# A change to a kernel

A Trainium2 kernel in Tile. Each change is traced through the code before it is run; then its result is given, and at the end why.

## The inputs

From the reference program:

~~~python
D_MODEL = 1024
BATCH = 1
SEQ = 256
DEPTH = 1
DEC_BATCH = 1
DEC_SEQ = 2048
PAST_LEN = 512
GRID_W = 64
EXPAND = 2
D_MIX = EXPAND * D_MODEL
D_SSD = D_MIX // 2
D_CONF = D_MIX - D_SSD
SSD_HEAD_DIM = 64
SSD_HEADS = D_SSD // SSD_HEAD_DIM
SSD_GROUPS = 2
HEADS_PER_GROUP = SSD_HEADS // SSD_GROUPS
D_STATE = 128
SSD_CONV_W = 5
SSD_CONV_CH = D_SSD + 2 * SSD_GROUPS * D_STATE
CHUNK = 128
N_DIR = 2
CONF_CONV_W = 31
EPS = 1e-6
I_Z = D_SSD
I_XBC = I_Z + SSD_CONV_CH
I_DT = I_XBC + N_DIR * SSD_HEADS
I_GA = I_DT + D_CONF
I_GB = I_GA + D_CONF
IN_COLS = I_GB + D_CONF
kernel_name = "hybrid_ssd_conformer_diffusion_step"
_drawn_inputs = setup_inputs
def setup_inputs(seed: int = 0) -> dict:
    key = jax.random.key(seed)
    ks = jax.random.split(key, 24)
    f32 = jnp.float32
    nrm = lambda k, shape, s: jax.random.normal(k, shape, f32) * s
    dt0 = jnp.exp(jax.random.uniform(ks[12], (DEPTH, N_DIR, SSD_HEADS), f32,
                                     np.log(1e-3).astype(np.float32), np.log(1e-1).astype(np.float32)))
    return {
        "x_prompt": nrm(ks[0], (BATCH, SEQ, D_MODEL), 1.0),
        "x_sample": nrm(ks[1], (DEC_BATCH, DEC_SEQ, D_MODEL), 1.0),
        "state_ssd": nrm(ks[2], (DEC_BATCH, DEPTH, N_DIR, SSD_HEADS, SSD_HEAD_DIM, D_STATE), 0.1),
        "c": nrm(ks[3], (DEC_BATCH, D_MODEL), 1.0),
        "c_ctx": nrm(ks[4], (D_MODEL,), 1.0),
        "w_mod": nrm(ks[5], (DEPTH, D_MODEL, 3 * D_MODEL), 0.2 * D_MODEL ** -0.5),
        "b_mod": nrm(ks[6], (DEPTH, 3 * D_MODEL), 0.02),
        "g_pre": 1.0 + nrm(ks[7], (DEPTH, D_MODEL), 0.1),
        "g_post": 1.0 + nrm(ks[8], (DEPTH, D_MODEL), 0.1),
        "w_in": nrm(ks[9], (DEPTH, D_MODEL, IN_COLS), D_MODEL ** -0.5),
        "ssd_conv_w": nrm(ks[10], (DEPTH, SSD_CONV_W, SSD_CONV_CH), SSD_CONV_W ** -0.5),
        "ssd_conv_b": nrm(ks[11], (DEPTH, SSD_CONV_CH), 0.01),
        "ssd_a_log": jnp.log(jax.random.uniform(ks[13], (DEPTH, N_DIR, SSD_HEADS), f32, 1.0, 16.0)),
        "ssd_dt_bias": dt0 + jnp.log(-jnp.expm1(-dt0)),
        "ssd_d": 1.0 + nrm(ks[14], (DEPTH, SSD_HEADS), 0.1),
        "ssd_norm_g": 1.0 + nrm(ks[15], (DEPTH, D_SSD), 0.1),
        "conf_conv_w": nrm(ks[16], (DEPTH, CONF_CONV_W, D_CONF), CONF_CONV_W ** -0.5),
        "conf_conv_b": nrm(ks[17], (DEPTH, D_CONF), 0.01),
        "conf_ln_g": 1.0 + nrm(ks[18], (DEPTH, D_CONF), 0.1),
        "conf_ln_b": nrm(ks[19], (DEPTH, D_CONF), 0.01),
        "w_out": nrm(ks[20], (DEPTH, D_MIX, D_MODEL), D_MIX ** -0.5),
    }
def setup_inputs(seed=0):
    import zlib
    import numpy as np
    out = dict(_drawn_inputs(seed))
    spreads = {}
    factors = {'state_ssd': 8.0,
     'g_post': 5.111,
     'ssd_conv_b': 3.146,
     'ssd_d': 7.882,
     'ssd_norm_g': 5.106,
     'conf_conv_b': 8.0,
     'conf_ln_g': 8.0,
     'conf_ln_b': 64.0}
    for name, (base, spread) in spreads.items():
        noise = np.random.default_rng([zlib.crc32(name.encode()), seed]).standard_normal(out[name].shape)
        drawn = base * np.exp(spread * noise) if base else spread * noise
        out[name] = __import__('jax').numpy.asarray(drawn.astype(out[name].dtype))
    for name, factor in factors.items():
        out[name] = (out[name] * factor).astype(out[name].dtype)
    return out
~~~

## The kernel

This version passes the check below. Parts that the changes do not touch are left out, as marked.

~~~python
from contextlib import ExitStack
import concourse.bass as bass
import concourse.tile as tile
from concourse import mybir
from concourse.masks import make_identity
from concourse._compat import with_exitstack
F32 = mybir.dt.float32
F32R = mybir.dt.float32r
BF16 = mybir.dt.bfloat16
AF = mybir.ActivationFunctionType
ALU = mybir.AluOpType
MUL, ADD, SUB, MAX, MIN = ALU.mult, ALU.add, ALU.subtract, ALU.max, ALU.min
PSUM = bass.MemoryType.PSUM
DRAM = bass.MemoryType.DRAM
P = 128
D = 1024
KT = D // P
NH = 16
HD = 64
NT = 18
# ... lines 21 to 36 stand in the diff
NCOL = 392
NEG = -1.0e30
LN_FLOOR = 2.0611536181902037e-09
def merge(a, na, b, nb):
    steps, x, y = [], 0, 0
    for _ in range(na + nb):
        if y * na >= x * nb and x < na or y >= nb:
            steps.append(a)
            x += 1
        else:
            steps.append(b)
            y += 1
    return steps
def take(gen, n):
    for _ in range(n):
        yield next(gen, None)
@with_exitstack
def backbone_kernel(ctx, tc, xa, xt_in, cols, rows, wconv, conf_b, gp_row, bg_row, state0, w_mod, w_dt, w_in, w_out,
                    y_ctx, y_lat, new_state):
    nc = tc.nc
    V, S, G, T, DMA = nc.vector, nc.scalar, nc.gpsimd, nc.tensor, nc.sync
    const = ctx.enter_context(tc.tile_pool(name="const", bufs=1))
    psp = ctx.enter_context(tc.tile_pool(name="psum", bufs=1, space=PSUM))
    drp = ctx.enter_context(tc.tile_pool(name="dram", bufs=1, space=DRAM))
    def bank(tag, name):
        return psp.tile([P, 512], F32, tag=tag, name=name, bufs=3 if tag == "mm" else 5)
    def dram(name, shape):
# ... lines 64 to 85 stand in the diff
    cv = const.tile([P, NCOL], F32, name="cv")
    DMA.dma_start(cv, cols)
    nhalf = const.tile([P, 1], F32, name="nhalf")
    G.memset(nhalf, -0.5)
    ones = const.tile([P, P], F32, name="ones")
    G.memset(ones, 1.0)
    eTb = const.tile([P, NT, NH], F32, name="eTb")
    S1 = const.tile([P, 2, KT], F32, name="S1")
    SH = const.tile([P, 2, KT], F32, name="SH")
    lnq = const.tile([P, 4, KT], F32, name="lnq")
# ... lines 96 to 100 left out
    bh = lambda t: t.unsqueeze(2).to_broadcast([P, 8, HD])
    def rstd_of(pool, ms, name):
        r = pool.tile([P, 1], F32, tag="rstd", name=name, bufs=4)
# ... lines 104 to 110 stand in the diff
            DMA.dma_start(dst[j * HD:(j + 1) * HD], src.partition_broadcast(HD))
    def state_out(d, Ssrc, pool, tag, bufs):
        for g in range(2):
            ps = bank("ss", f"so{d}{g}")
            for c in range(4):
                T.transpose(ps[:, c * P:(c + 1) * P], Ssrc[g][:, c * P:(c + 1) * P], ident)
            so = pool.tile([P, 512], F32, tag=tag, name=f"son{d}{g}", bufs=bufs)
            S.copy(so, ps)
            DMA.dma_start(new_state[d, g * 8:(g + 1) * 8].rearrange("(c h) p n -> (h p) c n", h=2),
                          so.rearrange("p (c n) -> p c n", n=P))
    def state_in(d, Sdst, st):
        DMA.dma_start(st, state0[d].rearrange("(c h) p n -> (h p) c n", h=2))
        for g in range(2):
            ps = bank("ss", f"si{d}{g}")
            for c in range(4):
                T.transpose(ps[:, c * P:(c + 1) * P], st[:, 4 * g + c, :], ident)
            S.copy(Sdst[g], ps)
# ... lines 128 to 135 stand in the diff
    pa = ph_a.enter_context(tc.tile_pool(name="pa", bufs=1))
# ... lines 137 to 143 stand in the diff
        return cp.tile([P, 1284], F32, tag="c5", name=name, bufs=5)
    rw = pa.tile([P, 64], F32, name="rw")
    dcol = pa.tile([P, 8], F32, name="dcol")
    nega = pa.tile([P, 32], F32, name="nega")
    cwh = pa.tile([P, 72], F32, name="cwh")
    V.tensor_scalar(cwh, cv[:, 0:72], 0.5, None, MUL)
# ... lines 150 to 156 stand in the diff
    Sf = [pa.tile([P, 512], F32, name=f"Sf{g}") for g in range(2)]
    sc = pa.tile([P, 2, 8], F32, name="sc")
    csl = cv[:, C_C:C_C + 16].rearrange("p (a k) -> p a k", k=8)
    S.activation(sc, csl, AF.Tanh, scale=0.5)
    V.tensor_scalar(sc, sc, 0.5, 0.5, MUL, ADD)
# ... lines 162 to 184 stand in the diff
                         start=(k == 0), stop=(k == KT - 1))
            yield
        mc = bank("ss", f"mc{h}")
        mr = slab(f"mr{h}")
        for s in range(4):
            (V.tensor_copy if s % 2 else S.copy)(mr[0:2, s * 256:(s + 1) * 256], mp[32 * s:32 * s + 2, 0:256])
# ... lines 191 to 194 left out
        ks = slice(4 * h, 4 * h + 4)
        bc4 = lambda c: cv[:, c + 4 * h:c + 4 * h + 4].unsqueeze(1).to_broadcast([P, 2, 4])
        V.scalar_tensor_tensor(S1[:, :, ks], m[:, 1], 1.0, bc4(C_BSC), ADD, ADD)
        V.tensor_tensor(S1[:, :, ks], S1[:, :, ks], bc4(C_GPRE), MUL)
# ... lines 199 to 226 stand in the diff
                S.activation(xt, xt, AF.Square, accum_out=ms)
                V.tensor_scalar(ms, ms, 1.0 / D, EPS, MUL, ADD)
# ... lines 229 to 235 stand in the diff
            t = ts.pop(k)
            q = k % 4
            T.matmul(pd[q * 32:(q + 1) * 32, :BN], wdt[:, k, :], t, start=(k < 4), stop=(k >= 4))
# ... lines 239 to 267 stand in the diff
        wl = wp.tile([P, KT, P], F32R, tag="wl", name=f"wl{c0}_{len(wcols)}", bufs=3)
        wh = wp.tile([P, KT, P], F32R, tag="wh", name=f"wh{c0}_{len(wcols)}", bufs=3)
        for u in range(2):
            ks = slice(4 * u, 4 * u + 4)
            wr = wp.tile([P, 4, P], F32, tag="wr", name=f"wr{c0}_{len(wcols)}{u}", bufs=2)
            t = WCOL.index(c0)
            DMA.dma_start(wr.rearrange("p k n -> p (k n)"), w_in[t * P:(t + 1) * P, u * 512:(u + 1) * 512])
            S.copy(wh[:, ks, :], wr)
            G.tensor_tensor(wl[:, ks, :], wr, wh[:, ks, :].bitcast(F32), SUB)
        return wh, wl
    wcols = []
    for half in range(2):
        wcols += [XBC0 + ct * P for ct in range(NCT)]
        for j in range(8):
            wcols += [GB0 + j * P, GA0 + j * P]
        wcols += [Z0 + j * P for j in range(8)] + [GS0 + j * P for j in range(8)]
    wq = []
    def next_w():
        while len(wq) < 3 and wcols:
            wq.append(load_w(wcols.pop(0)))
        return wq.pop(0)
# ... lines 289 to 308 stand in the diff
        S.activation(e, e, AF.Exp, scale=-1.0)
        yield
        V.tensor_scalar(s, e, 2.0, None, ADD)
        V.reciprocal(s, s)
        V.tensor_tensor(s, s, e, MUL)
        V.tensor_tensor(s2, s, s, MUL)
        V.tensor_scalar(q, s2, 1.0 / 15.0, None, MUL)
        for m in (13, 11, 9, 7, 5, 3):
            V.scalar_tensor_tensor(q, q, 1.0 / m, s2, ADD, MUL)
# ... lines 318 to 328 left out
        pc = bank("ss", f"pc{half}")
        pt = bank("ss", f"pt{half}")
        tri = pa.tile([P, 512], F32, tag="sb", name=f"tri{half}", bufs=1)[:, 0:2 * P].rearrange("p (d l) -> p d l", d=2)
        for d in range(2):
            sg = 1 - 2 * d
            G.affine_select(tri[:, d, :], ones, pattern=[[sg, P]], compare_op=ALU.is_ge, fill=0.0, base=0,
# ... lines 335 to 338 left out
        T.matmul(pt[:, 0:n * 32], ones, la, start=True, stop=True)
# ... lines 340 to 343 left out
        V.tensor_copy(tot, pt[:, 0:n * 32].rearrange("p (i h) -> p i h", h=32))
        V.tensor_tensor(ld, ld, lc, SUB)
        V.tensor_tensor(e, ld, tot, ADD)
        S.activation(e, e, AF.Exp)
# ... lines 348 to 355 stand in the diff
            lr = ev(f"lr{half}{a}")
            V.tensor_copy(lr[:w, 0:P], pl[:w, 0:P])
            S.activation(lr[:w, P:2 * P], pl[:w, 0:P], AF.Exp)
            DMA.dma_start(LT[half][a * P:a * P + w, :], lr[:w, 0:P])
            DMA.dma_start(EL[half][a * P:a * P + w, :], lr[:w, P:2 * P])
        yield
    def xbc_unit(half, ct, hb, tails):
        w = next_w()
        raw = slab(f"raw{half}_{ct}")
        if half == 0:
            G.memset(raw[:, 0:2], 0.0)
# ... lines 367 to 382 stand in the diff
        a = slab(f"cva{half}_{ct}")
# ... lines 384 to 390 stand in the diff
        yield
        S.activation(raw[:, :n], a[:, :n], AF.Tanh)
        yield
        V.scalar_tensor_tensor(a[:, :n], raw[:, :n], 1.0, a[:, :n], ADD, MUL)
        DMA.dma_start(XB[half][ct * P:(ct + 1) * P, :], a[:, :n])
        yield
    def xbc_phase(half, first, hb, prep, tails, dtp):
        def tail_step():
            if tails and next(tails[0], 0) == 0:
# ... lines 400 to 406 stand in the diff
                    s += 1
# ... lines 408 to 416 stand in the diff
            next(u, None)
        tail_step()
# ... lines 419 to 427 stand in the diff
            next(dtp, None)
        for _ in dtp:
            pass
# ... lines 431 to 455 stand in the diff
            wg = big(f"wg{k}")
            DMA.dma_start(wg, w_mod[k * P:(k + 1) * P, 2 * D:3 * D])
            for a in range(2):
                if k == 0:
                    V.tensor_scalar(acc[a][:, :D], wg, sc[:, a, 0:1], None, MUL)
                else:
                    V.scalar_tensor_tensor(acc[a][:, :D], wg, sc[:, a, k:k + 1], acc[a][:, :D], MUL, ADD)
            yield
        br = [slab("bgr0")[0:1, :D], slab("bgr1")[0:1, :D]]
        DMA.dma_start(br[0], bg_row)
        DMA.dma_start(br[1], gp_row)
        for a in range(2):
            for n in range(2):
                ps = bank("ss", f"gp{a}{n}")
                cs = slice(n * 512, (n + 1) * 512)
                T.matmul(ps[0:1, :], ones[:, 0:1], acc[a][:, cs], start=True, stop=True)
                o = big(f"gr{a}{n}")[0:1, :512]
                V.tensor_tensor(o, ps[0:1, :], br[0][:, cs], ADD)
# ... lines 474 to 476 left out
    def ctx_conv(j):
        g = big(f"cg{j}")
        G.memset(g[:, 0:15], 0.0)
        G.memset(g[:, 271:286], 0.0)
# ... lines 481 to 489 left out
        ps = bank("ss", f"cps{j}")
        for t in range(2):
            T.transpose(ps[:, t * P:(t + 1) * P], acc[:, t * P:(t + 1) * P], ident)
        o = g[:, 768:1024]
        S.mul(o, ps[:, :256], 0.5)
# ... lines 495 to 497 left out
    def lat_conv(j, lp, kbuf):
        cbb = lp.tile([P, HD], F32, tag="cbb", name=f"cbb{j}", bufs=2)
        for h in range(2):
            c0 = j * P + h * 64
            DMA.dma_start(cbb[h * 64:(h + 1) * 64], conf_b[c0:c0 + 64].partition_broadcast(64))
# ... lines 503 to 510 left out
        def expand(u):
            kt = kbuf[u % 2]
            for c4 in range(4):
                rs = slice(c4 * 32, (c4 + 1) * 32)
                src = kd[rs].rearrange("p r (h u q) -> u p h q r", h=2, u=4)[u]
                for h in range(2):
                    eng = S.copy if c4 % 2 else V.tensor_copy
# ... lines 518 to 522 left out
        for u in range(4):
            kt = kbuf[u % 2]
            ps = bank("ss", f"cp{j}_{u}")
            for q in range(4):
                for h in range(2):
                    T.matmul(ps[h * 64:(h + 1) * 64, q * P:(q + 1) * P], x[:, h * 16 + u * 4 + q, :], kt[:, h * 4 + q, :],
# ... lines 529 to 532 left out
            V.scalar_tensor_tensor(vt[:, ::-1, u * 16:(u + 1) * 16].rearrange("p r c -> p c r"),
                                   ps.rearrange("p (c r) -> p c r", r=32), 0.5,
                                   cbb[:, u * 16:(u + 1) * 16].unsqueeze(2).to_broadcast([P, 16, 32]), MUL, ADD)
        for h in range(2):
            c0 = j * P + h * 64
# ... lines 538 to 544 stand in the diff
        DMA.dma_start(bc, xb_slice(i, 8, 4))
        el = None
        if i != 0:
            el = pa.tile([P, 8, P], F32, tag="el", name=f"el{i}", bufs=1)
        E = {}
        def load_lb(g, hq):
            for d in range(2):
                lb = pa.tile([P, 4, P], F32, tag=f"lb{d}", name=f"lb{i}{g}{hq}{d}", bufs=4)
                r0 = il * 32 + d * NH + g * 8 + hq * 4
                DMA.dma_start(lb.rearrange("p h l -> p (h l)"),
                              LT[half][r0:r0 + 4, :].rearrange("h l -> (h l)").partition_broadcast(P))
                E[g, hq, d] = lb
        def mask(g, hq):
            if i != 0:
                q = 4 * g + 2 * hq
                for j in range(2):
                    rs = slice(j * HD, (j + 1) * HD)
                    S.activation(el[rs, q:q + 2, :], E[g, hq, 0][rs, j::2, :], AF.Exp)
            for d in range(2):
                sg = 1 - 2 * d
                G.affine_select(E[g, hq, d], E[g, hq, d], pattern=[[0, 4], [sg, P]], compare_op=ALU.is_ge, fill=NEG,
                                base=0, channel_multiplier=-sg)
        def decay(g, hq):
            for d in range(2):
                lb = E[g, hq, d]
                c = d * NH + g * 8 + hq * 4
                for h in range(4):
                    S.activation(lb[:, h, :], lb[:, h, :], AF.Exp, bias=WB[:, i, c + h:c + h + 1])
# ... lines 573 to 576 left out
        xt, px, py, pst, po = {}, {}, {}, {}, {}
        def x_in(g):
            px[g] = bank("ss", f"px{i}{g}")
            for c in range(4):
                T.transpose(px[g][:, c * P:(c + 1) * P], xT[:, 4 * g + c, :], ident)
        def x_out(g):
            xt[g] = pa.tile([P, 512], F32, tag="xt", name=f"xt{i}{g}", bufs=2)
# ... lines 584 to 602 left out
        def off(g):
# ... lines 604 to 632 left out
        def close(g):
            y = yg[g]
            V.tensor_tensor(y, y, py[g].rearrange("p (q l) -> p q l", l=P), ADD)
            if i != 0:
                G.tensor_tensor(y, y, po[g], ADD)
            DMA.dma_start(YP[i][:, g * 512:(g + 1) * 512], y.rearrange("p q l -> p (q l)"))
# ... lines 639 to 700 left out
        close(1)
        yield
        if i == NCTX - 1:
            state_out(0, Sf, pa, "yo", 1)
            state_in(0, Sf, big("sti0").rearrange("p (q n) -> p q n", n=P))
            yield
    def scan(tiles):
        gens = [pass_a(i) for i in tiles]
        live, t = [], 0
        while gens or live:
            if gens and t % 6 == 0:
                live.append(gens.pop(0))
            for g in list(live):
                if next(g, 0) == 0:
                    live.remove(g)
            t += 1
            yield
    def interleave(blocks, side, n):
        done = 0
        total = len(side)
        for a, _ in enumerate(blocks):
            want = min(total, -(-total * (a + 1) // n))
            while done < want:
                next(side[done], None)
                done += 1
        while done < total:
            next(side[done], None)
            done += 1
# ... lines 729 to 731 left out
    def run(gen):
        for _ in gen:
            pass
# ... lines 735 to 743 stand in the diff
    run(modulation(0))
    DMA.dma_start(wdt.rearrange("p k n -> p (k n)"), w_dt)
    for _ in range(4):
        next(prep)
        next(mod)
    next(mod)
    for _ in range(4):
        next(first[0])
        next(first[1])
        next(mod)
    next(prep)
    for _ in range(4):
        next(prep, None)
        next(first[0])
        next(first[1])
    run(prep)
    DMA.dma_start(rw, rows[0:64].partition_broadcast(P))
    for j in range(2):
        DMA.dma_start(dcol[j * HD:(j + 1) * HD],
# ... lines 763 to 776 stand in the diff
                if b > 0:
                    s += 1
                    if s % 2 == 0:
                        next(prep, None)
# ... lines 781 to 791 stand in the diff
    for u in range(2):
# ... lines 793 to 802 stand in the diff
    ph_a.close()
    ph_1 = ExitStack()
    wo1 = ph_1.enter_context(tc.tile_pool(name="wo1", bufs=1))
    p0 = ph_1.enter_context(tc.tile_pool(name="p0", bufs=1))
    WH, WL = {}, {}
    def load_wo(k, pool):
        wl = pool.tile([P, D], F32R, name=f"wol{k}", tag=f"wol{k}")
        wh = pool.tile([P, D], F32R, name=f"woh{k}", tag=f"woh{k}")
        wr = p0.tile([P, D], F32, tag=("yh", "yl")[k % 2], name=f"wst{k}", bufs=2)
        DMA.dma_start(wr, w_out[k * P:(k + 1) * P, :])
        if k < 8:
            g = cv[:, C_NORMG + k:C_NORMG + k + 1]
            S.activation(wh, wr, AF.Copy, scale=g)
            V.scalar_tensor_tensor(wl, wr, g, wh.bitcast(F32), MUL, SUB)
        else:
            S.copy(wh, wr)
            (G if k in (8, 10, 12, 14) else V).tensor_tensor(wl, wr, wh.bitcast(F32), SUB)
        WH[k], WL[k] = wh, wl
# ... lines 821 to 824 left out
    def ssd_pre(i, first):
        ct = p0.tile([P, 2, P], F32, tag="ct", name=f"ct{i}", bufs=1)
        DMA.dma_start(ct, xb_slice(i, 10, 2))
# ... lines 828 to 830 left out
        DMA.dma_start(z, chan_slice(ZS, i))
        if not first:
            el = p1.tile([P, 8, P], F32, tag="el", name=f"elb{i}", bufs=1)
            decay_rows(el, i, 1)
        for g in range(2):
            gs = slice(4 * g, 4 * g + 4)
            st = p1.tile([P, 512], F32, tag="st", name=f"stl{i}{g}", bufs=1)
            DMA.dma_start(st, ST[i][:, g * 512:(g + 1) * 512])
            if not first:
                po = bank("ss", f"qo{i}{g}")
                for q in range(4):
                    T.matmul(po[:, q * P:(q + 1) * P], Sb[g][:, q * P:(q + 1) * P], ct[:, g, :], start=True, stop=True)
                V.tensor_tensor(el[:, gs, :], el[:, gs, :], y8(po), MUL)
                V.tensor_tensor(y[:, gs, :], y[:, gs, :], el[:, gs, :], ADD)
                G.tensor_tensor(b3(Sb[g]), b3(Sb[g]), bh(eTb[:, i, g * 8:(g + 1) * 8]), MUL)
                G.tensor_tensor(Sb[g], Sb[g], st, ADD)
# ... lines 847 to 850 left out
        G.tensor_tensor(z[:, 0:4, :], z[:, 0:4, :], z[:, 4:8, :], ADD)
        G.tensor_tensor(z[:, 0:2, :], z[:, 0:2, :], z[:, 2:4, :], ADD)
        G.tensor_tensor(z[:, 0, :], z[:, 0, :], z[:, 1, :], ADD)
        return y, z
    def ssd_norm(i, yz):
        y, z = yz
        pm = bank("ss", f"pm{i}")
        T.matmul(pm[:, 0:1], z[:, 0, :], ones[:, 0:1], start=True, stop=True)
        ms = p1.tile([P, 1], F32, tag="ms", name=f"yms{i}", bufs=2)
        V.tensor_scalar(ms, pm[:, 0:1], 1.0 / D, 4.0 * EPS, MUL, ADD)
        r = rstd_of(p1, ms, f"yr{i}")
        return y, r, pm
    def ssd_scale(i, yrp):
        y, r, pm = yrp
        T.matmul(pm[:, P:2 * P], r.to_broadcast([P, P]), ident, start=True, stop=True)
        V.tensor_tensor(y, y, pm[:, P:2 * P].unsqueeze(1).to_broadcast([P, 8, P]), MUL)
        return ssd_hl(i, y)
    def ssd_hl(i, y):
        yh = p0.tile([P, 8, P], F32R, tag="yh", name=f"yh{i}", bufs=2)
        yl = p0.tile([P, 8, P], F32R, tag="yl", name=f"yl{i}", bufs=2)
        S.copy(yh, y)
        V.tensor_tensor(yl, y, yh.bitcast(F32), SUB)
# ... lines 873 to 879 stand in the diff
    gg = {}
    def load_gg(a):
        t = p3.tile([P, D], F32, tag="gg", name=f"gg{a}", bufs=1)
        DMA.dma_start(t, GGD[a].partition_broadcast(P))
        gg[a] = t
    def conf_pre(i):
        n = p2.tile([P, D], F32, tag="cn", name=f"cn{i}", bufs=1)
        DMA.dma_start(n, CVC[i * P:(i + 1) * P, :] if i < 2 else CVL[(i - 2) * P:(i - 1) * P, :])
        bs = p2.tile([P, 12], F32, tag="bs", name=f"bs{i}", bufs=2)
        for h in range(2):
            V.bn_stats(bs[:, 6 * h:6 * h + 6], n[:, h * 512:(h + 1) * 512])
        mv = p2.tile([P, 2], F32, tag="mv", name=f"mv{i}", bufs=2)
        V.bn_aggr(mv, bs)
        V.tensor_scalar(mv[:, 1:2], mv[:, 1:2], EPS, None, ADD)
        r = rstd_of(p2, mv[:, 1:2], f"cr{i}")
        V.tensor_scalar(n, n, mv[:, 0:1], r, SUB, MUL)
        return n
    def conf_act(i, n):
        gs = p2.tile([P, 8, P], F32, tag="gs", name=f"gsl{i}", bufs=1)
        DMA.dma_start(gs, chan_slice(GS, i))
        v = p2.tile([P, 8, P], F32, tag="v", name=f"v{i}", bufs=1)
        for g in range(2):
            ps = bank("ss", f"ct{i}{g}")
            th = p2.tile([P, 4, P], F32, tag="th", name=f"th{i}{g}", bufs=1)
            for c in range(4):
                k = 4 * g + c
                T.transpose(ps[:, c * P:(c + 1) * P], n[:, k * P:(k + 1) * P], ident)
            for c in range(4):
                k = 4 * g + c
                pc = ps[:, c * P:(c + 1) * P]
                S.activation(th[:, c, :], pc, AF.Tanh, bias=lnq[:, 1, k:k + 1], scale=lnq[:, 0, k:k + 1])
                if k % 2:
                    S.activation(v[:, k, :], pc, AF.Identity, bias=lnq[:, 3, k:k + 1], scale=lnq[:, 2, k:k + 1])
                else:
                    V.tensor_scalar(v[:, k, :], pc, lnq[:, 2, k:k + 1], lnq[:, 3, k:k + 1], MUL, ADD)
            o = slice(4 * g, 4 * g + 4)
            V.scalar_tensor_tensor(v[:, o, :], th, 1.0, v[:, o, :], ADD, MUL)
            V.tensor_tensor(v[:, o, :], v[:, o, :], gs[:, o, :], MUL)
        return v
    def conf_hl(i, v):
        ph = p2.tile([P, 8, P], F32R, tag="ph", name=f"ph{i}", bufs=1)
        pl = p2.tile([P, 8, P], F32R, tag="pl", name=f"pl{i}", bufs=1)
        S.copy(ph, v)
        V.tensor_tensor(pl, v, ph.bitcast(F32), SUB)
        return ph, pl
    def out_part(pso, hl, k0, k1, ns=(0, 1)):
        a, b = hl
        for k in range(k0, k1):
            for m, (lhs, w) in enumerate(((a, WH[k]), (a, WL[k]), (b, WH[k]))):
# ... lines 929 to 931 left out
    def finish(i, pso, halves):
        x = p3.tile([P, D], F32, tag="xr", name=f"xr{i}", bufs=1)
        DMA.dma_start(x, xa[i * P:(i + 1) * P, :])
        o = p3.tile([P, D], F32, tag="o", name=f"o{i}", bufs=1)
        ms = p3.tile([P, 2], F32, tag="ms2", name=f"oms{i}", bufs=2)
        for n in range(2):
            S.activation(o[:, n * 512:(n + 1) * 512], pso[n], AF.Square, accum_out=ms[:, n:n + 1])
        V.tensor_tensor(ms[:, 0:1], ms[:, 0:1], ms[:, 1:2], ADD)
        V.tensor_scalar(ms[:, 0:1], ms[:, 0:1], 1.0 / D, EPS, MUL, ADD)
        r = rstd_of(p3, ms[:, 0:1], f"or{i}")
        g = gg[1 if i < NCTX else 0]
        for n in range(2):
            cs = slice(n * 512, (n + 1) * 512)
# ... lines 945 to 949 left out
        dst = y_ctx[i * P:(i + 1) * P, :] if i < NCTX else y_lat[(i - NCTX) * P:(i - NCTX + 1) * P, :]
        for cs in (slice(0, 512), slice(512, D)) if halves else (slice(0, D),):
            DMA.dma_start(dst[:, cs], o[:, cs])
    pso = {}
    def banks(i):
# ... lines 955 to 988 stand in the diff
    for a, i in enumerate(order):
        nxt = order[a + 1] if a + 1 < NT else None
        pt = conf_hl(i, v)
        banks(i)
        out_part(pso[i], yh, 0, 3)
        if nxt is not None:
            n = conf_pre(nxt)
        out_part(pso[i], yh, 3, 8)
        out_part(pso[i], pt, 8, 10)
        if nxt is not None:
            yr = ssd_norm(nxt, yz)
            v = conf_act(nxt, n)
        out_part(pso[i], pt, 10, 12)
        if nxt is not None:
            yh = ssd_scale(nxt, yr)
        if nxt is None:
            out_part(pso[i], pt, 12, 16, (0,))
            out_part(pso[i], pt, 12, 16, (1,))
        else:
            out_part(pso[i], pt, 12, 16)
        if a + 2 < NT:
            yz = ssd_pre(order[a + 2], order[a + 2] == NCTX - 1)
# ... lines 1011 to 1014 left out
    ph_1.close()
_SHAPES = [((NCTX * P, D), "float32"), ((LAT, D), "float32"), ((2, NH, HD, P), "float32")]
def kernel(**inputs):
    import numpy as np
    import concourse.bacc as _bacc
# ... lines 1020 to 1022 left out
    cols = np.concatenate(
        [
# ... lines 1025 to 1034 left out
            chan(a["b_mod"][0, :D], 8),
            chan(a["b_mod"][0, D:2 * D], 8),
# ... lines 1037 to 1039 left out
    wpad = np.zeros((D, 64), a["conf_conv_w"].dtype)
# ... lines 1041 to 1043 left out
    part = lambda c, n: a["w_in"][0][:, c:c + n].reshape(KT, P, n).transpose(1, 0, 2).reshape(P, KT * n)
    arrays = {
# ... lines 1046 to 1052 left out
        "bg_row": a["b_mod"][:, 2 * D:],
        "state0": a["state_ssd"][0, 0],
        "w_mod": a["w_mod"][0],
        "w_dt": part(DT0, 32),
        "w_in": np.concatenate([part(c, P) for c in WCOL], axis=0),
# ... lines 1058 to 1064 stand in the diff
    with tile.TileContext(nc, schedule_with_timeline_sim=True) as tc:
        backbone_kernel(tc, *args)
    r = _run(nc, [arrays], core_ids=[0])
    o = [r.results[0][f"out_{i}"] for i in range(3)]
    return o[0].reshape(1, NCTX * P, D), o[1].reshape(1, LAT, D), o[2].reshape(1, 1, 2, NH, HD, P)
~~~

## The check

Each version is built for the chip and then run in the instruction-level simulator with its race detector on. The run must end, and the outputs must be finite and agree with the reference within bounds. A version can fail by a data race, a semaphore race, a deadlock, NaN or inf, wrong values, a read of memory that it has not written, or a refusal by the build. The simulator fills memory that was never written with NaN and refuses most reads of bytes that still belong to an earlier tile. Tile gives a tile its slot at its first write; tiles of one tag take their slots in the order in which the code first writes them, while other ready work may be reordered; a deadlock over slots is found when the kernel is built.

## Change 1, to the kernel above

~~~diff
--- before.py
+++ after.py
@@ -21,16 +21,19 @@
 NCTX = 2
 LAT = 2048
 EPS = 1e-6
-HTILES = 9
-BLK = 3
-BN = BLK * P
+HT = (10, 8)
+TOK = (0, 256, 768, 1280, 1792)
+BNS = (256, 512, 512, 512, 512)
+ORDER = ((1, 2, 0), (3, 4))
+SLOT = (0, 1, 2, 1, 2)
+RAWO = (2, 260, 772, 130, 642)
 NF = 3
 PREP = 16
 Z0, XBC0, DT0, GA0, GB0, GS0 = 0, 1024, 2560, 2592, 3616, 4640
 WCOL = [c + j * 128 for c, n in ((XBC0, 12), (GA0, 8), (GB0, 8), (Z0, 8), (GS0, 8)) for j in range(n)]
 NCT = 12
-N1 = 1026
-N2 = 1280
+N1 = 1280
+N2 = 1152
 CW = 31
 C_CONVW, C_CONVB, C_GPRE, C_NORMG, C_LNG, C_LNB = 0, 60, 72, 80, 88, 96
 C_CONFW, C_CONFB, C_C, C_BSH, C_BSC = 104, 352, 360, 376, 384
@@ -64,22 +67,24 @@
         return drp.tile(shape, F32, tag=name, name=name)
     XB = [dram(f"xb{h}", [NCT * P, n]) for h, n in ((0, N1), (1, N2))]
     HALO = dram("halo", [NCT, P, 130])
-    ZS = [dram(f"zs{h}", [D, HTILES * P]) for h in range(2)]
+    ZS = [dram(f"zs{h}", [D, HT[h] * P]) for h in range(2)]
     GL = [dram(f"gl{j}", [P, NT * P]) for j in range(KT)]
-    GS = [dram(f"gs{h}", [D, HTILES * P]) for h in range(2)]
+    GS = [dram(f"gs{h}", [D, HT[h] * P]) for h in range(2)]
     CVC = dram("cvc", [NCTX * P, D])
     CVL = dram("cvl", [LAT, D])
     YP = [dram(f"yp{i}", [P, D]) for i in range(NT)]
     ST = [dram(f"st{i}", [P, D]) for i in range(NT)]
-    LT = [dram(f"lt{h}", [HTILES * 32, P]) for h in range(2)]
-    EL = [dram(f"el{h}", [HTILES * 32, P]) for h in range(2)]
+    LT = [dram(f"lt{h}", [HT[h] * 32, P]) for h in range(2)]
+    EL = [dram(f"el{h}", [HT[h] * 32, P]) for h in range(2)]
     GGD = dram("ggd", [2, D])
     def xb_slice(i, c0, n):
-        h = 0 if i < 8 else 1
-        off = i * P if i < 2 else (258 + (i - 2) * P if i < 8 else (i - 8) * P)
+        h = 0 if i < 9 else 1
+        off = i * P if i < 2 else (258 + (i - 2) * P if i < 9 else (i - 9) * P)
         return XB[h][c0 * P:(c0 + n) * P, off:off + P].rearrange("(c p) t -> p c t", p=P)
+    def place(i):
+        return (0, i) if i < HT[0] else (1, i - HT[0])
     def chan_slice(buf, i):
-        h, il = i // HTILES, i % HTILES
+        h, il = place(i)
         return buf[h][:, il * P:(il + 1) * P].rearrange("(c p) t -> p c t", p=P)
     ident = const.tile([P, P], F32, name="ident")
     make_identity(nc, ident)
@@ -104,7 +109,7 @@
         G.tensor_tensor(r, ms, nhalf, ALU.pow)
         return r
     def decay_rows(dst, i, d):
-        h, il = i // HTILES, i % HTILES
+        h, il = place(i)
         r0 = il * 32 + d * NH
         for j in range(2):
             src = EL[h][r0:r0 + NH, :].rearrange("(q j) l -> j q l", j=2)[j]
@@ -128,8 +133,8 @@
     ph_h = ExitStack()
     wp = ph_h.enter_context(tc.tile_pool(name="wp", bufs=1, side="right"))
     evp = ph_h.enter_context(tc.tile_pool(name="evp", bufs=1, side="right"))
-    ph_b = [ExitStack() for _ in range(BLK)]
-    hps = [None] * BLK
+    ph_b = [ExitStack() for _ in range(3)]
+    hps = [None] * 3
     for b in (2, 1, 0):
         hps[b] = ph_b[b].enter_context(tc.tile_pool(name=f"hp{b}", bufs=1, side="right"))
     ph_a = ExitStack()
@@ -137,7 +142,7 @@
     ph_c = ExitStack()
     cp = ph_c.enter_context(tc.tile_pool(name="cp", bufs=1, side="right"))
     def ev(name):
-        return evp.tile([P, BN], F32, tag="ev", name=name, bufs=3)
+        return evp.tile([P, 512], F32, tag="ev", name=name, bufs=3)
     def big(name):
         return cp.tile([P, D], F32, tag="x4", name=name, bufs=3)
     def slab(name):
@@ -150,7 +155,7 @@
     cfb2 = pa.tile([P, 8], F32, name="cfb2")
     V.tensor_scalar(cfb2, cv[:, C_CONFB:C_CONFB + 8], 2.0, None, MUL)
     wdt = pa.tile([P, KT, 32], F32, name="wdt")
-    DT = pa.tile([P, HTILES, 32], F32, name="DT")
+    DT = pa.tile([P, HT[0], 32], F32, name="DT")
     WB = pa.tile([P, NT, 32], F32, name="WB")
     WS = pa.tile([P, NT, 32], F32, name="WS")
     eTf = pa.tile([P, NT, NH], F32, name="eTf")
@@ -162,23 +167,21 @@
     V.tensor_tensor(sc, sc, csl, MUL)
     xin = {}
     def load_x(b):
-        for t in range(BLK):
-            i = b * BLK + t
+        for i in range(TOK[b] // P, (TOK[b] + BNS[b]) // P):
             xin[i] = cp.tile([P, D], F32, tag="x4", name=f"xin{i}", bufs=3)
             DMA.dma_start(xin[i], xa[i * P:(i + 1) * P, :])
     def modulation(h):
         mp = bank("mm", f"mp{h}")
         for k in range(KT):
-            if h == 1 and k in (3, 4):
-                wm = pa.tile([P, 2, 512], F32, tag=("xT", "el")[k - 3], name=f"wm{h}_{k}", bufs=1)
-            elif h == 1 and k > 4:
+            if h == 1 and k in (4, 5):
+                wm = pa.tile([P, 2, 512], F32, tag=("xT", "el")[k - 4], name=f"wm{h}_{k}", bufs=1)
+            elif h == 1 and k > 5:
                 wm = cp.tile([P, 2, 512], F32, tag="x4", name=f"wm{h}_{k}", bufs=3)
             else:
-                if k % 3 == 0:
-                    b, tag = ((1, "a"), (1, "b"), (2, "a"), (2, "b"))[3 * h + k // 3]
-                    wms, n = hps[b].tile([P, 3, 2, 512], F32, tag=tag, name=f"wm{h}_{k}"), 0
-                wm = wms[:, n]
-                n += 1
+                w = 2 if h else 4
+                if k % w == 0:
+                    wms = hps[0 if h else 2].tile([P, w, 2, 512], F32, tag="ab"[k // w], name=f"wm{h}_{k}")
+                wm = wms[:, k % w]
             DMA.dma_start(wm, w_mod[k * P:(k + 1) * P, 0:2 * D].rearrange("p (s c) -> p s c", s=2)[:, :, h * 512:(h + 1) * 512])
             for s in range(4):
                 T.matmul(mp[32 * s:32 * s + 2, 0:256], sc[:, :, k], wm[:, s // 2, s % 2 * 256:s % 2 * 256 + 256],
@@ -199,28 +202,31 @@
         V.tensor_tensor(SH[:, :, ks], m[:, 0], bc4(C_BSH), ADD)
         yield
     def hprep(b, out):
-        hh = hps[b % 3].tile([P, KT, BN], F32R, tag="a", name=f"hh{b}")
-        hl = hps[b % 3].tile([P, KT, BN], F32R, tag="b", name=f"hl{b}")
-        out.append((hh, hl))
+        o, BN = TOK[b], BNS[b]
+        nt = BN // P
+        hh = hps[SLOT[b]].tile([P, KT, BN], F32R, tag="a", name=f"hh{b}")
+        hl = hps[SLOT[b]].tile([P, KT, BN], F32R, tag="b", name=f"hl{b}")
+        out[b] = (hh, hl)
+        a = 1 if b == 0 else 0
         rs = []
         ts = {}
         def load_t(k):
             ts[k] = pa.tile([P, 512], F32, tag=f"lb{k % 2}", name=f"ht{b}_{k}", bufs=4)[:, :BN]
-            DMA.dma_start(ts[k], xt_in[k * P:(k + 1) * P, b * BN:(b + 1) * BN])
-        if b == 0:
-            pms = [bank("ss", f"pms{t}") for t in range(BLK)]
+            DMA.dma_start(ts[k], xt_in[k * P:(k + 1) * P, o:o + BN])
+        if b == 1:
+            pms = [bank("ss", f"pms{t}") for t in range(nt)]
             for k in range(KT):
                 load_t(k)
-                sq = ev(f"sq{k}")
+                sq = ev(f"sq{k}")[:, :BN]
                 S.activation(sq, ts[k], AF.Square)
-                for t in range(BLK):
+                for t in range(nt):
                     T.matmul(pms[t][:, 0:1], sq[:, t * P:(t + 1) * P], ones[:, 0:1], start=(k == 0), stop=(k == KT - 1))
         else:
             load_x(b)
-        for t in range(BLK):
-            i = b * BLK + t
-            ms = evp.tile([P, 1], F32, tag="ms", name=f"ms{i}", bufs=3)
-            if b == 0:
+        for t in range(nt):
+            i = o // P + t
+            ms = evp.tile([P, 1], F32, tag="ms", name=f"ms{i}", bufs=4)
+            if b == 1:
                 V.tensor_scalar(ms, pms[t][:, 0:1], 1.0 / D, EPS, MUL, ADD)
             else:
                 xt = xin.pop(i)
@@ -229,7 +235,7 @@
             rs.append(rstd_of(evp, ms, f"xr{i}"))
         yield
         pr = bank("ss", f"pr{b}")
-        for t in range(BLK):
+        for t in range(nt):
             T.matmul(pr[:, t * P:(t + 1) * P], rs[t].to_broadcast([P, P]), ident, start=True, stop=True)
         pd = bank("ss", f"pd{b}")
         def split(k):
@@ -239,29 +245,27 @@
             V.tensor_copy(hh[:, k, :], t)
             (V if k % 4 == 3 else G).tensor_tensor(hl[:, k, :], t, hh[:, k, :].bitcast(F32), SUB)
         for k in range(KT):
-            if b > 0:
+            if b != 1:
                 load_t(k)
             t = ts[k]
             V.tensor_tensor(t, t, pr[:, :BN], MUL)
-            parts = ((0, 256, 1), (256, BN, 0)) if b == 0 else ((0, BN, 0),)
-            for c0, c1, a in parts:
-                S.activation(t[:, c0:c1], t[:, c0:c1], AF.Identity, bias=SH[:, a, k:k + 1], scale=S1[:, a, k:k + 1])
-            if k > 0 and not (b == 0 and k == 4):
+            S.activation(t, t, AF.Identity, bias=SH[:, a, k:k + 1], scale=S1[:, a, k:k + 1])
+            if k > 0 and not (b == 1 and k == 4):
                 split(k - 1)
-            if b == 0 and k == 3:
+            if b == 1 and k == 3:
                 split(k)
             yield
         split(KT - 1)
         yield
         d4 = ev(f"d4_{b}")
-        S.copy(d4, pd[:, :BN])
+        S.copy(d4[:, :BN], pd[:, :BN])
         yield
         pt = bank("ss", f"pdt{b}")
-        for t in range(BLK):
+        for t in range(nt):
             T.transpose(pt[:, t * P:(t + 1) * P], d4[:, t * P:(t + 1) * P], ident)
         yield
-        t0 = (b % BLK) * BLK
-        V.tensor_reduce(DT[:, t0:t0 + BLK, :], pt[:, :BN].rearrange("p (t q h) -> p t h q", t=BLK, q=4),
+        t0 = place(o // P)[1]
+        V.tensor_reduce(DT[:, t0:t0 + nt, :], pt[:, :BN].rearrange("p (t q h) -> p t h q", t=nt, q=4),
                         mybir.AxisListType.X, ADD)
         yield
     def load_w(c0):
@@ -289,20 +293,21 @@
     def mm_cm(ps, w, h):
         wh, wl = w
         hh, hl = h
+        BN = hh.shape[2]
         for k in range(KT):
             T.matmul(ps[:, :BN], wh[:, k, :], hh[:, k, :], start=(k == 0), stop=False)
             T.matmul(ps[:, :BN], wh[:, k, :], hl[:, k, :], start=False, stop=False)
             T.matmul(ps[:, :BN], wl[:, k, :], hh[:, k, :], start=False, stop=(k == KT - 1))
             yield
     def dt_post(half):
-        n = HTILES
-        sl = slice(half * n, half * n + n)
+        n = HT[half]
+        sl = slice(half * HT[0], half * HT[0] + n)
         tb = pa.tile([P, D], F32, tag="el", name=f"dtb{half}", bufs=1)
         dt = pa.tile([P, 512], F32, tag="yo", name=f"dtv{half}", bufs=1)[:, 0:n * 32].rearrange("p (i h) -> p i h", h=32)
-        v = DT
+        v = DT[:, 0:n, :]
         f3 = lambda t, o: t[:, o:o + n * 32].rearrange("p (i h) -> p i h", h=32)
         e, ld = WS[:, sl, :], WB[:, sl, :]
-        s, q, s2 = f3(tb, 0), f3(tb, 288), f3(tb, 576)
+        s, q, s2 = f3(tb, 0), f3(tb, 320), f3(tb, 640)
         lc, tot, la = s, q, s2
         V.tensor_tensor(v, v, rw[:, 0:32].unsqueeze(1).to_broadcast([P, n, 32]), ADD)
         V.scalar_tensor_tensor(e, v, -1.0, v, MUL, MAX)
@@ -348,8 +353,8 @@
         S.activation(eTf[:, sl, :], tot[:, :, 0:NH], AF.Exp)
         S.activation(eTb[:, sl, :], tot[:, :, NH:32], AF.Exp)
         yield
-        lcf = tb[:, 0:288]
-        for a in range(3):
+        lcf = tb[:, 0:n * 32]
+        for a in range(-(-n // 4)):
             w = min(4, n - 4 * a) * 32
             pl = bank("ss", f"pl{half}{a}")
             T.transpose(pl[:w, 0:P], lcf[:, a * P:a * P + w], ident)
@@ -367,16 +372,11 @@
             G.memset(raw[:, 258:260], 0.0)
         else:
             DMA.dma_start(raw[:, 0:130], HALO[ct])
-            G.memset(raw[:, 1282:1284], 0.0)
-        for b in range(BLK):
+            G.memset(raw[:, 1154:1156], 0.0)
+        for b in ORDER[half]:
             ps = bank("mm", f"xp{half}_{ct}_{b}")
             yield from mm_cm(ps, w, hb[b])
-            if half == 0 and b == 0:
-                S.copy(raw[:, 2:258], ps[:, 0:256])
-                S.copy(raw[:, 260:388], ps[:, 256:384])
-            else:
-                o = (4 if half == 0 else 130) + b * BN
-                S.copy(raw[:, o:o + BN], ps[:, 0:BN])
+            S.copy(raw[:, RAWO[b]:RAWO[b] + BNS[b]], ps[:, 0:BNS[b]])
         tails.append(conv5(half, ct, raw))
     def conv5(half, ct, raw):
         n = N1 if half == 0 else N2
@@ -384,7 +384,7 @@
         S.activation(a[:, :n], raw[:, 0:n], AF.Identity, bias=cwh[:, C_CONVB + ct:C_CONVB + ct + 1],
                      scale=cwh[:, ct * 5:ct * 5 + 1])
         if half == 0:
-            DMA.dma_start(HALO[ct], raw[:, 1026:1156])
+            DMA.dma_start(HALO[ct], raw[:, 1154:1284])
         yield
         for t in range(1, 5):
             V.scalar_tensor_tensor(a[:, :n], raw[:, t:t + n], cwh[:, ct * 5 + t:ct * 5 + t + 1], a[:, :n], MUL, ADD)
@@ -400,7 +400,8 @@
                 tails.pop(0)
                 if tails:
                     next(tails[0], 0)
-        for b in range(BLK):
+        nb = len(ORDER[half])
+        for b in range(nb):
             s = 0
             for u in first:
                 for _ in range(8):
@@ -408,9 +409,9 @@
                     if half == 0 and b == 0 and u is not first[-1]:
                         continue
                     next(u)
-                    if b < BLK - 1 and s * PREP // (8 * NF) > (s - 1) * PREP // (8 * NF):
+                    if b < nb - 1 and s * PREP // (8 * NF) > (s - 1) * PREP // (8 * NF):
                         next(prep[b], None)
-            if b < BLK - 1:
+            if b < nb - 1:
                 for _ in prep[b]:
                     pass
         for u in first:
@@ -419,9 +420,9 @@
         m = 0
         for _ in chain(xbc_unit(half, ct, hb, tails) for ct in range(NF, NCT)):
             m += 1
-            if m % 5 == 0:
+            if m % (5, 3)[half] == 0:
                 tail_step()
-            if m % 14 == 7:
+            if m % (14, 9)[half] == 4:
                 next(dtp, None)
         while tails:
             tail_step()
@@ -431,25 +432,26 @@
     def gab_unit(half, j, hb):
         wb = next_w()
         wa = next_w()
-        for b in range(BLK):
+        for b in ORDER[half]:
+            BN, o = BNS[b], TOK[b]
             pg = bank("mm", f"gb{half}_{j}_{b}")
             yield from mm_cm(pg, wb, hb[b])
-            th = ev(f"gth{half}_{j}_{b}")
+            th = ev(f"gth{half}_{j}_{b}")[:, :BN]
             S.activation(th, pg[:, :BN], AF.Tanh, scale=0.5)
             pa_ = bank("mm", f"ga{half}_{j}_{b}")
             yield from mm_cm(pa_, wa, hb[b])
             V.scalar_tensor_tensor(th, th, 1.0, pa_[:, :BN], ADD, MUL)
-            o = (half * BLK + b) * BN
             DMA.dma_start(GL[j][:, o:o + BN], th)
-    def silu_unit(half, c0, dst, j, hb):
+    def silu_unit(half, c0, dst, j, hb, order=None):
         w = next_w()
-        for b in range(BLK):
+        for b in order or ORDER[half]:
+            BN, o = BNS[b], TOK[b] - half * HT[0] * P
             ps = bank("mm", f"sp{half}_{c0}_{j}_{b}")
             yield from mm_cm(ps, w, hb[b])
-            th = ev(f"sth{half}_{c0}_{j}_{b}")
+            th = ev(f"sth{half}_{c0}_{j}_{b}")[:, :BN]
             S.activation(th, ps[:, :BN], AF.Tanh, scale=0.5)
             V.scalar_tensor_tensor(th, th, 1.0, ps[:, :BN], ADD, MUL)
-            DMA.dma_start(dst[half][j * P:(j + 1) * P, b * BN:(b + 1) * BN], th)
+            DMA.dma_start(dst[half][j * P:(j + 1) * P, o:o + BN], th)
     def gate_rows():
         acc = [slab(f"gacc{a}") for a in range(2)]
         for k in range(KT):
@@ -538,7 +540,7 @@
             DMA.dma_start(CVL[:, c0:c0 + 64].rearrange("(r w) c -> w r c", w=64), vt[h * 64:(h + 1) * 64])
         yield
     def pass_a(i):
-        half, il = i // HTILES, i % HTILES
+        half, il = place(i)
         xT = pa.tile([P, 8, P], F32, tag="xT", name=f"xT{i}", bufs=1)
         DMA.dma_start(xT, xb_slice(i, 0, 8))
         bc = pa.tile([P, 4, P], F32, tag="bc", name=f"bc{i}", bufs=2)
@@ -735,9 +737,9 @@
     def post(half, nb):
         return chain([gab_unit(half, j, hb) for j in range(8)] + [silu_unit(half, Z0, ZS, j, hb) for j in range(8)]
                      + [silu_unit(half, GS0, GS, j, hb) for j in range(nb)])
-    hb = []
+    hb = {}
     mod = modulation(1)
-    prep = hprep(0, hb)
+    prep = hprep(1, hb)
     tails = []
     first = [xbc_unit(0, ct, hb, tails) for ct in range(NF)]
     next(prep)
@@ -763,14 +765,13 @@
                       rows[64:80].rearrange("(q j) -> j q", j=2)[j].partition_broadcast(HD))
     S.activation(nega, rw[:, 32:64], AF.Exp)
     V.tensor_scalar(nega, nega, -1.0, None, MUL)
-    xbc_phase(0, first, hb, [hprep(1, hb), hprep(2, hb)], tails, dt_post(0))
+    xbc_phase(0, first, hb, [hprep(2, hb), hprep(0, hb)], tails, dt_post(0))
     extra = chain([gate_rows()] + [ctx_conv(j) for j in range(8)])
-    interleave(post(0, 6), merge(scan(range(8)), 52, extra, 9 + 8 * 7), 90 * 8)
-    hb2 = []
-    last = [silu_unit(0, GS0, GS, 6, hb), silu_unit(0, GS0, GS, 7, hb)]
-    prep = hprep(3, hb2)
+    interleave(post(0, 6), merge(scan(range(9)), 58, extra, 9 + 8 * 7), 90 * 8)
+    last = [silu_unit(0, GS0, GS, j, hb, (1, 2, 0)) for j in (6, 7)]
+    prep = hprep(3, hb)
     s = 0
-    for b in range(BLK):
+    for b in range(3):
         for u in last:
             for _ in range(8):
                 next(u)
@@ -781,11 +782,11 @@
     for u in last:
         run(u)
     run(prep)
-    hb = hb2
     tails = []
     first = [xbc_unit(1, ct, hb, tails) for ct in range(NF)]
-    xbc_phase(1, first, hb, [hprep(4, hb), hprep(5, hb)], tails, dt_post(1))
+    xbc_phase(1, first, hb, [hprep(4, hb)], tails, dt_post(1))
     ph_c.close()
+    ph_b[0].close()
     ph_l = ExitStack()
     lp = ph_l.enter_context(tc.tile_pool(name="lp", bufs=1, side="right"))
     kbuf = [lp.tile([P, 8, P], F32, name=f"kbuf{u}") for u in range(2)]
@@ -793,10 +794,10 @@
         G.memset(kbuf[u], 0.0)
     blocks = post(1, 5)
     extra = chain([lat_conv(j, lp, kbuf) for j in range(8)])
-    sc_ = scan(range(8, NT))
-    run(take(blocks, 32))
-    interleave(take(blocks, 32), [sc_] * 4, 32)
-    interleave(take(blocks, 66 * 8), merge(sc_, 60, extra, 8 * 6), 66 * 8)
+    sc_ = scan(range(9, NT))
+    run(take(blocks, 24))
+    interleave(take(blocks, 24), [sc_] * 4, 24)
+    interleave(take(blocks, 344), merge(sc_, 54, extra, 8 * 6), 344)
     run(sc_)
     run(extra)
     ph_l.close()
@@ -873,7 +874,7 @@
         return yh, yl
     for k in range(6):
         load_wo(k, wo1)
-        run(take(blocks, 6))
+        run(take(blocks, 5))
     state_in(1, Sb, p0.tile([P, 8, P], F32, tag="yl", name="sti1", bufs=2))
     p1 = ph_1.enter_context(tc.tile_pool(name="p1", bufs=1))
     order = list(range(NT - 1, NCTX - 1, -1)) + [1, 0]
@@ -955,34 +956,32 @@
         pso[i] = [bank("ss" if i % 2 and q else "mm", f"op{i}_{q}") for q in range(2)]
     i = order[0]
     wo2 = ph_1.enter_context(tc.tile_pool(name="wo2", bufs=1))
-    run(take(blocks, 6))
+    run(take(blocks, 5))
     yz = ssd_pre(i, False)
-    run(take(blocks, 6))
-    load_wo(6, wo2)
+    run(take(blocks, 5))
+    for k in range(6, 9):
+        load_wo(k, wo2)
+        run(take(blocks, 8))
     run(blocks)
     last = [silu_unit(1, GS0, GS, j, hb) for j in range(5, 8)]
-    for b in range(BLK):
-        for u in last:
+    for b in range(2):
+        for n, u in enumerate(last):
             run(take(u, 8))
-        if b == 0:
-            yr = ssd_norm(i, yz)
-            ph_b[0].close()
-            wo3 = ph_1.enter_context(tc.tile_pool(name="wo3", bufs=1))
-            for k in range(7, 10):
-                load_wo(k, wo3)
-        if b == 1:
-            yh = ssd_scale(i, yr)
-            ph_b[1].close()
-            p2 = ph_1.enter_context(tc.tile_pool(name="p2", bufs=1))
-            n = conf_pre(i)
+            if b == 0 and n == 1:
+                yr = ssd_norm(i, yz)
+            if b == 1 and n == 0:
+                ph_b[1].close()
+                p2 = ph_1.enter_context(tc.tile_pool(name="p2", bufs=1))
+                yh = ssd_scale(i, yr)
+                nrm = conf_pre(i)
     for u in last:
         run(u)
-    v = conf_act(i, n)
+    v = conf_act(i, nrm)
     ph_b[2].close()
     ph_h.close()
     p3 = ph_1.enter_context(tc.tile_pool(name="p3", bufs=1))
     wo4 = ph_1.enter_context(tc.tile_pool(name="wo4", bufs=1, side="right"))
-    for k in range(10, 16):
+    for k in range(9, 16):
         load_wo(k, wo4)
     load_gg(0)
     yz = ssd_pre(order[1], False)
@@ -1058,7 +1057,7 @@
         "w_out": a["w_out"][0],
     }
     arrays = {f"in_{k}": np.ascontiguousarray(v) for k, v in arrays.items()}
-    nc = _bacc.Bacc("TRN2", target_bir_lowering=False, num_devices=1)
+    nc = _bacc.Bacc("TRN2", target_bir_lowering=False, num_devices=1, dynamic_dma_scratch_size=1024)
     args = [nc.dram_tensor(k, v.shape, mybir.dt.from_np(v.dtype), kind="ExternalInput").ap() for k, v in arrays.items()]
     for i, (shape, dtype) in enumerate(_SHAPES):
         args.append(nc.dram_tensor(f"out_{i}", shape, mybir.dt.from_np(np.dtype(dtype)), kind="ExternalOutput").ap())
~~~

### Trace

1. Hunks in order.
- Constants: `HT`, `TOK`, `BNS`, `ORDER`, `SLOT` and `RAWO` replace the uniform 384-column blocks. N1=1280, N2=1152.
- DRAM `zs/gs/lt/el` are resized; `xb_slice` splits at tile 9; `place` is new.
- Pools `hp0..2` get unequal tiles; `ev` becomes 512 wide; `DT` holds 10 tiles.
- `modulation` stages through hp2 (h=0) or hp0 (h=1), then tags xT, el, x4.
- `hprep` takes a per-block width and segment; its four-tile blocks use four `pms` banks; `ms` has 4 bufs.
- `mm_cm`, `dt_post`, `xbc_unit`, `conv5`, `xbc_phase`, `gab_unit`, `silu_unit` and `pass_a` take the new indices.
- The driver has a new order; hp0 closes before `lp`; take counts change.
- wo2 takes k=6..8, wo3 goes, wo4 takes 9..15; norm, scale and conf_pre move.
- The DMA scratch is set to 1024.

2. Conv geometry, half 0. Raw holds zeros at 0:2 and 258:260, block 0 at 2:258, block 1 at 260:772 and block 2 at 772:1284, so the 1284-wide slab is full. Output p reads raw p..p+4, at most 1279+4=1283. Context token t lands at output t, latent t at 258+t. Tile 8 starts at 258+6·128=1026 and ends at 1154, within 1280.

3. Half 1. HALO takes raw 1154:1284, that is latents 894..1023, 130 columns into raw 0:130. Block 3 (token 1280, latent 1024) goes to 130:642, block 4 to 642:1154, zeros to 1154:1156. Output 0 is centred on raw 2 = latent 896, which is tile 9. Tile 17 ends at 1152=N2. Every byte read is written, and the HALO copy is issued before `raw` is overwritten by Tanh.

4. Other indices. `place`: tile 9 is (0,9), tile 10 is (1,0). DT starts are 0, 2, 6 for blocks 0, 1, 2 and 0, 4 for blocks 3, 4, filling 10 and 8. In `dt_post`, s/q/s2 at 0, 320, 640 end at 960 of 1024; `yo` needs 320 of 512. Transpose widths are 128, 128, 64 for n=10 and 128, 128 for n=8. ZS/GS columns are 0..1279, and in half 1 0 and 512. Lines 335-343 are partly hidden; what shows uses `n * 32`.

5. Is `hb[b]` present when read? Units in `first` spend 8 steps on block 1; `prep[0]` = hprep(2) is drained before step 9 asks for `hb[2]`, then hprep(0) before the third block. In half 1, hprep(3) is run before the first block and hprep(4) is drained before the second. Present each time. dt_post(0) first steps after both preps drain, so DT is whole.

6. Is a slot overwritten while needed? hprep(3) shares hp1 with block 1. The last silu units use order (1,2,0); each takes 8 steps on block 1, which emits all its matmuls, and prep starts only at `b > 0`. hprep(4) on hp2 comes after both units run out. hp0 closes after the last half-0 reader and after cp, in stack order. `ph_b[1].close()` comes at b=1, n=0, when all three last units have emitted their block 3 matmuls. No later reader exists.

7. Modulation. h=0: two tiles of 4·2·512·4 = 16 KiB in hp2, equal to hh's 8·512·4. h=1: k=0,1 to "a", 2,3 to "b", 8 KiB each, equal to hh0's 8·256·4; 4 and 5 to xT and el; 6 and 7 to x4. Block 1 is wholly latent, a=0; block 0 is context, a=1. mod reaches nine steps before prep's k=4, so S1 columns 4..7 are emitted before their read.

8. `load_x` now issues four tiles on three x4 slots before the first Square. Can that lock? The fourth load needs `xin[0]` released; its Square needs only the first load, not the fourth. Released, so no cycle. `rstd` has 4 bufs for the four live `rs`; `ms` has 4. PSUM "ss": four `pms` plus `pr` fill five, and `pd` follows once the `pms` reads free theirs; those reads wait on nothing in `pd`.

9. The pr matmuls each use start in one bank. The Trainium skill's PSUM page says such a start clears the bank's written bits but not data; no accumulation follows in those columns, so values stay. `pd` accumulates per 32-partition quadrant with k<4 starting, and quadrants are independent there. Width 512 in fp32 is exactly one bank.

10. c5 slots (5). A conv costs about four tail steps. Half 1 gives 16/3, over five per unit, so the backlog of three shrinks. At unit 4: raw1, raw2, raw3, cva1, raw4 make five, with raw0 and cva0 done. No lock.

11. GL readers against emission. Half 0: gab j ends at step 48(j+1), block 0 last. ctx_conv j starts after about 9+7j extra steps of 65 over 720, near 100+77j. For j=0: 48 against 100; j=7: 384 against 640. Half 1: gab j ends at 32(j+1), minus the 48 already taken: j=0 done, j=7 at 208. lat_conv 7 begins after the 48 extra steps, in `run(extra)`. All writes precede.

12. Counts. post(1,5) has 256+128+80=464 steps; 24+24+344=392, then 30, 5, 5, 24 leave 8 for `run(blocks)`. Z ends at 384, before ssd_pre at 427. scan(9) gets 58 where 8 tiles had 52, six per tile. GS 5..7 finish before conf_act reads them.

13. Space, as growth over the passing version. First phase: hp 73728 to 81920 (+8192), ev 4608 to 6144 (+1536), DT +128, ms +32 padded: 9888 B. The scratch falls from the 16 KiB the SBUF page gives to 1 KiB, returning 15360. wo2 moment: wo2 +16384, hp 73728 to 65536, ev +1536, ms +32: +9760. p2 moment: hp 24576 to 32768, ev +1536, ms +32, one weight pair fewer (−8192): +1568. p3: the same sixteen pairs in all. Each is covered by 15360. The lp phase shrinks.

14. Does the small scratch starve anything? By the DMA page of the Trainium skill only GpSimd-issued DMAs keep SBUF rings; every printed `dma_start` is `nc.sync`. The builder's minimum is not shown.

15. Names: `nrm` feeds the first conf_act, and `n` is set by conf_pre(nxt) before its use in the loop. WH/WL get all 16 keys: 0-5, 6-8, 9-15. `BN` is local wherever printed.

16. Nothing found fails. The riskiest accesses are hprep(3) reusing hp1, closed by the (1,2,0) order with `if b > 0`, and the space, closed by 9888 < 15360. The remaining doubt is hidden lines and the scratch argument. The forecast is that the version passes.

Verdict before the run: it passes the check (chance of passing: 83 in 100).

### Result

The version passed the check. It also gave the right result on a Trainium2 chip.

## Why change 1 passed

A near version deadlocked:

~~~text
DeadlockException: Deadlock detected!
Tile cva1_5_8117 (needed by I-8118, InstActivation from kernel.py::384) is waiting for a slot of tag 'c5' of pool 'cp' (bufs=5); all of that tag's slots are held by raw1_5_7778, raw1_6_7852, raw1_7_7933, raw1_8_8015, raw1_9_8101.
Tile lb10000_8797 (needed by I-8798, InstDMACopy from kernel.py::556) is waiting for a slot of tag 'lb0' of pool 'pa' (bufs=4); all of that tag's slots are held by lb9000_8468, lb9010_8549, lb9100_8603, lb9110_8656.
[cut]
~~~

From that version to this one:

~~~diff
--- before.py
+++ after.py
@@ -421,7 +421,7 @@
         for _ in chain(xbc_unit(half, ct, hb, tails) for ct in range(NF, NCT)):
             m += 1
-            if m % 5 == 0:
+            if m % (5, 3)[half] == 0:
                 tail_step()
-            if m % 14 == 7:
+            if m % (14, 9)[half] == 4:
                 next(dtp, None)
         while tails:
~~~

The tight place is tag `c5` of pool `cp`, with five slots. In half 1 `ORDER[1]` has two blocks, so each `xbc_unit` yields 16 times and adds one raw slab. `conv5` has four yields, and the `tail_step` that ends one tail also starts the next, so each tail costs four tail steps.

With `m % (5, 3)[half]`, half 1 gets 16/3 tail steps per unit, more than four, so the backlog shrinks. Raw 4 appears at m=17 beside raw 1 to 3 and cva 1, exactly five. Raw 5 appears at m=33, before tail 2's last step but with no allocation pending there: raw 2, cva 2 and raw 3 to 5, again five.

The near version kept `m % 5 == 0` for both halves, 3.2 steps per unit. Tail 1 starts at m=20, then one every 20: tail 5 at m=100. Raw 9 is first written at m=97, earlier in the code. The message shows exactly this: `cva1_5_8117` waits while `raw1_5` to `raw1_9` hold all five, and `raw1_5` can be released only through that tail. The rule that first writes of one tag go in code order makes it a cycle; the build finds it. The `lb10000_8797` wait is likely downstream, since `pass_a` of tile 9 reads `XB[1]`, which those convolutions write.

The trace in hindsight. The forecast was right, and step 10 decided it: its 16/3 rate and its five slabs at unit 4 recount correctly, though it did not follow unit 5, which also stays at five.

Step 8 is false in "The fourth load needs `xin[0]` released": `xin[0]` belongs to block 0, which loads two tiles. The four-tile blocks passing through `load_x` begin at `xin[6]`, `xin[10]` and `xin[14]`; the conclusion stands. Its count of four `pms` plus `pr` filling five leaves out `mc0`, a bank of the same tag that `run(modulation(0))` takes between them, so `pr` itself already needs a freed slot; the `pms` reads free theirs without waiting on `pr` or `pd`, so no cycle follows. Step 1 gives `pms` banks to the four-tile blocks, but by `if b == 1` only block 1 uses them.

Step 13 took the scratch saving as 15360 bytes and step 14 left the builder's minimum open; the pass settles that the build accepts 1024 and fits. Step 4's hidden `dt_post` lines and step 11's hidden yields in `ctx_conv` and `lat_conv` rested on left-out code; the pass bears out the conclusions, not the counts.

To carry over. When a change shortens the unit that produces slabs of a tag, recount how many drain steps each unit grants against the steps one drained item costs, and list the tag's slots at each first write in code order.
